# A change to a kernel

A Trainium2 kernel in raw Bass for eight cores. Each change is traced through the code before it is run; then its result is given, and at the end why.

## The inputs

From the reference program:

~~~python
D_MODEL = 1024
BATCH = 4
SEQ = 8192
DEPTH = 1
DEC_BATCH = 8
DEC_SEQ = 32
PAST_LEN = 4096
CHUNK = 64
D_MIX = D_MODEL
M_HEADS = 4
M_DIM = (D_MIX // 2) // M_HEADS
A_HEADS = 8
A_KV_HEADS = 2
A_GROUP = A_HEADS // A_KV_HEADS
A_DIM = (D_MIX // 2) // A_HEADS
WINDOW = 128
WIN_CHUNKS = WINDOW // CHUNK
D_FF = 4 * D_MODEL
EPS = 1e-6
M_W = M_HEADS * M_DIM
A_QW = A_HEADS * A_DIM
A_KW = A_KV_HEADS * A_DIM
SPLITS = (M_W, M_W, M_W, M_W, M_HEADS, M_HEADS, A_QW, A_KW, A_KW)
N_IN = sum(SPLITS)
def setup_inputs(seed: int = 0) -> dict:
    key = jax.random.key(seed)
    ks = jax.random.split(key, 24)
    f32 = jnp.float32
    wb = min(WINDOW, PAST_LEN)
    def nrm(k, shape, scale):
        return jax.random.normal(k, shape, f32) * scale
    b_i = nrm(ks[13], (DEPTH, M_HEADS), 0.1)
    b_f = jnp.linspace(3.0, 6.0, M_HEADS, dtype=f32)[None, :] + nrm(ks[14], (DEPTH, M_HEADS), 0.1)
    return {
        'x_prompt': nrm(ks[0], (BATCH, SEQ, D_MODEL), 1.0),
        'x_sample': nrm(ks[1], (DEC_BATCH, DEC_SEQ, D_MODEL), 1.0),
        'c_prompt': nrm(ks[2], (BATCH, D_MODEL), 1.0),
        'c_sample': nrm(ks[3], (DEC_BATCH, D_MODEL), 1.0),
        'cache_swa_k': nrm(ks[4], (DEPTH, DEC_BATCH, wb, A_KV_HEADS, A_DIM), 1.0),
        'cache_swa_v': nrm(ks[5], (DEPTH, DEC_BATCH, wb, A_KV_HEADS, A_DIM), 1.0),
        'state_mlstm_C': nrm(ks[6], (DEPTH, DEC_BATCH, M_HEADS, M_DIM, M_DIM), 0.1),
        'state_mlstm_n': nrm(ks[7], (DEPTH, DEC_BATCH, M_HEADS, M_DIM), 0.1),
        'state_mlstm_m': nrm(ks[8], (DEPTH, DEC_BATCH, M_HEADS), 1.0),
        'w_ada': nrm(ks[9], (DEPTH, D_MODEL, 6 * D_MODEL), 0.5 * D_MODEL ** -0.5),
        'b_ada': nrm(ks[10], (DEPTH, 6 * D_MODEL), 0.02),
        'g_norm1': 1.0 + nrm(ks[11], (DEPTH, D_MODEL), 0.02),
        'w_in': nrm(ks[12], (DEPTH, D_MODEL, N_IN), D_MODEL ** -0.5),
        'b_gates': jnp.concatenate([b_i, b_f], axis=-1),
        'g_q': 1.0 + nrm(ks[15], (DEPTH, A_DIM), 0.02),
        'g_k': 1.0 + nrm(ks[16], (DEPTH, A_DIM), 0.02),
        'sinks': nrm(ks[17], (DEPTH, A_HEADS), 0.5),
        'g_mlstm_out': 1.0 + nrm(ks[18], (DEPTH, M_HEADS, M_DIM), 0.02),
        'w_out': nrm(ks[19], (DEPTH, D_MIX, D_MODEL), D_MIX ** -0.5),
        'g_norm2': 1.0 + nrm(ks[20], (DEPTH, D_MODEL), 0.02),
        'w_up': nrm(ks[21], (DEPTH, D_MODEL, D_FF), D_MODEL ** -0.5),
        'w_down': nrm(ks[22], (DEPTH, D_FF, D_MODEL), D_FF ** -0.5),
    }
~~~

## The kernel

This version passes the check below. Parts that the changes do not touch are left out, as marked.

~~~python
import numpy as np
from contextlib import ExitStack
import concourse.bass as bass
import concourse.mybir as mybir
from concourse.bass_utils import run_bass_kernel_spmd
F32 = mybir.dt.float32
BF16 = mybir.dt.bfloat16
AF = mybir.ActivationFunctionType
ALU = mybir.AluOpType
AX = mybir.AxisListType
D = 1024
KC = 8
# ... lines 13 to 21 left out
def build_program(NM, NP):
    nc = bass.Bass("TRN2", target_bir_lowering=False)
    es = ExitStack()
    NPT, NMT = NP // 512, NM // 512
    NBLK = 4 * NMT
# ... lines 27 to 50 left out
    with es:
# ... lines 52 to 93 left out
        vsw = [sb("vsw%d" % i, [128, 2, 65], BF16) for i in range(5)]
# ... lines 95 to 156 left out
        def tensor_program(e):
# ... lines 158 to 257 left out
            def akvg(k):
                e.wait_ge(S("d_hg"), k + 1)
                rel = ("d_kn", 1 if k == 0 else 2) if k in (0, NBLK) else ("a_akv", 3 * (k + 1) + 3)
# ... lines 261 to 270 left out
            def gates_a(k):
                T = Tk(k)
                e.wait_ge(S("a_g"), 2 * k + 2)
                pb = ring(("gt", k), "d_gt", 10 * k + 10)
                e.matmul(pb[0:T, 0:4], lhsT=maskT[0:T, 0:T], rhs=lf[0:T, 0, :], start=True, stop=True)
                e.matmul(pb[0:4, 4:5], lhsT=lf[0:T, 0, :], rhs=ones_f[0:T, 0:1], start=True, stop=True).then_inc(S("p_nf"), 1)
# ... lines 277 to 336 left out
            def pv(k, kv):
# ... lines 338 to 342 left out
                for g in range(4):
                    for ti in range(2):
                        ks, Tb = (prev(k), 128) if ti == 0 else (slot(k), T)
                        i = e.matmul(pa[0:T, g * 65:(g + 1) * 65], lhsT=Pm[2 * kv + ti][0:Tb, g * 128:g * 128 + T], rhs=vsw[ks][0:Tb, kv, :], start=(ti == 0), stop=(ti == 1))
# ... lines 347 to 368 left out
            def ffn(k, x):
                u, groups = ffn_upto(k, x, pos)
                for kind, s in groups:
                    if kind == "up":
                        q = 16 * u + s // 4
                        if s == 0:
                            e.wait_ge(S("d_h2g"), u + 1)
                        if s % 4 == 0:
                            e.wait_ge(S("ld_fs%d" % (q % 2)), 16 * (q // 2 + 1))
                        pb = fring(("up", u, s), "a_re", 32 * u + s + 1)
                        for kc in range(KC):
                            i = e.matmul(pb, lhsT=fs[q % 2][:, kc, (s % 4) * 128:(s % 4 + 1) * 128], rhs=h2T[u % 2][:, kc, :], start=(kc == 0), stop=(kc == KC - 1))
                        i.then_inc(S("p_up"), 1)
                    elif kind == "ups":
                        if s == 0:
                            e.wait_ge(S("d_h2s"), 1)
                        pb = fring(("ups", s), "a_us", s + 1)
                        for m in range(4):
                            for kc in range(KC):
                                i = e.matmul(pb[:, m * TS:(m + 1) * TS], lhsT=fs[s % 2][:, kc, m * 128:(m + 1) * 128], rhs=h2s[:, kc, :], start=(kc == 0), stop=(kc == KC - 1))
                        i.then_inc(S("p_us"), 1)
                    elif kind == "dn":
                        c, g = divmod(s, 4)
                        q = 16 * u + 8 + c
                        if g == 0:
                            e.wait_ge(S("ld_fs%d" % (q % 2)), 16 * (q // 2 + 1))
                            pb = fring(("dn", u, c), "d_y", 8 * u + c + 1)
                        if c == 0:
                            e.wait_ge(S("d_sq"), 32 * u + 8 * g + 8)
                        pb = bank(place[("dn", u, c)])
                        w = fs[q % 2].rearrange("p a b -> p (a b)").rearrange("p (j n) -> p j n", n=128)
                        for j in range(8 * g, 8 * g + 8):
                            i = e.matmul(pb, lhsT=w[:, j, :], rhs=uT[:, j, :], start=(j == 0), stop=(j == 31))
                        if g == 3:
                            i.then_inc(S("p_dn"), 1)
                    else:
                        if s == 0:
                            e.wait_ge(S("d_us"), 8)
                        pb = fring(("dns", s), "d_ys", s + 1)
                        w = fs[s % 2].rearrange("p a b -> p (a b)").rearrange("p (j n) -> p j n", n=128)
                        for j in range(32):
                            i = e.matmul(pb[:, 0:TS], lhsT=w[:, j, :], rhs=uTs[:, j, :], start=(j == 0), stop=(j == 31))
                        i.then_inc(S("p_ds"), 1)
# ... lines 412 to 425 left out
                    if b == 3:
                        pgates_c(t)
                    if t + 1 < NPT:
                        n1(4 * t + 4 + b, 128)
                    if b == 1:
                        pgates_a(t)
                    if b == 2:
                        pgates_b(t)
                for b in range(4):
                    pkv(t, b, C_V, "pv4", "d_vp", "p_vp")
                if t == NPT - 2:
                    for j in range(4, 8):
                        mod(j)
            pstate(NPT - 1)
            tokmm(ring(("pkv", 0), "a_akv", 3), hTp[(NPT - 1) % 2][:, :, 384:512], C_AK, 256, 128).then_inc(S("p_pkv"), 1)
            kt(0, 128)
            kt(1, 128)
            n1(ni(0), TS)
            n1(ni(1), 128)
            akvg(0)
            gates_a(0)
            kt(2, TS)
            gates_b(0)
            gates_c(0)
            ring_state["pool"] = list(range(2, 8))
            ring_state["at"] = 0
            for k in range(NBLK + 6):
                main = k <= NBLK
                if k == 0:
                    e.wait_ge(S("ld_winb"), 16)
                if main:
                    aq(k)
                if 1 <= k <= NBLK + 1:
                    mt(k - 1)
                ffn(k, 1)
                if main:
                    qk(k, C_Q, "q", "a_q", "p_q")
                ffn(k, 2)
                if 1 <= k <= NBLK + 1:
                    if k == 1:
                        e.wait_ge(S("d_wout"), 1)
                    wo(k - 1, 0)
                if main:
                    qk(k, C_K, "k", "a_k", "p_k")
                ffn(k, 3)
                if 1 <= k <= NBLK + 1:
                    wo(k - 1, 1)
                ffn(k, 4)
                if main:
                    vv(k)
                    ffn(k, 5)
                    qtr(k)
                    scores(k)
                    ffn(k, 6)
                    oo(k)
                    ktr(k)
                    ffn(k, 7)
                    lg(k, 0)
                    if k + 2 <= NBLK:
                        n1(ni(k + 2), 128)
                    ffn(k, 8)
                    lg(k, 1)
                    state(k)
                    ffn(k, 9)
                    lg(k, 2)
                    num(k)
                    ffn(k, 10)
                    lg(k, 3)
                ffn(k, 11)
                if k == 0:
                    for j in range(8, 12):
                        mod(j)
                if k == 1:
                    e.wait_ge(S("d_dg"), KC)
                    pp = ring2(("ga1",), "d_fold", 1)
                    for c in range(KC):
                        i = e.matmul(pp[:, c // 4, (c % 4) * 128:(c % 4 + 1) * 128], lhsT=ones_f[:, :], rhs=sq[:, c, :], start=True, stop=True)
                    i.then_inc(S("p_ga1"), 1)
                if k < NBLK:
                    akvg(k + 1)
# ... lines 506 to 517 stand in the diff
                    ffn(k, 15)
                    gates_c(k + 1)
                ffn(k, 16)
        def scalar_program(e):
            last = {"sq": None}
            def act(out, in_, func, sem=None, **kw):
                i = e.activation(out=out, in_=in_, func=func, **kw)
                if sem is not None:
                    i.then_inc(S(sem), 1)
                return i
            def sq_free():
                if last["sq"] is not None:
                    e.wait_ge(S(last["sq"][0]), last["sq"][1])
            def sq1(i_, x, T):
                sq_free()
                act(sq[:, :, 0:T], x, AF.Square, "a_sq1")
                last["sq"] = ("d_r1", i_ + 1)
            def rstd1(i_, T):
                e.wait_ge(S("p_n1"), i_ + 1)
                act(rs1[:, 0:T], bank(place[("n1", i_)])[:, 0:T], AF.Ln, "a_rs1", scale=1.0 / D, bias=EPS)
                e.wait_ge(S("a_rs1"), 2 * i_ + 1)
                act(rs1[:, 0:T], rs1[:, 0:T], AF.Exp, "a_rs1", scale=-0.5)
            def sq2(k):
                T = Tk(k)
                e.wait_ge(S("d_x2"), 2 * k + 2)
                sq_free()
                act(sq[:, :, 0:T], x2v(k), AF.Square, "a_sq2")
                last["sq"] = ("d_r2", k + 1)
            def rstd2(k):
                T = Tk(k)
                e.wait_ge(S("p_n2"), k + 1)
                act(rs2[:, 0:T], bank(place[("n2", k)])[:, 0:T], AF.Ln, "a_rs2", scale=1.0 / D, bias=EPS)
                e.wait_ge(S("a_rs2"), 2 * k + 1)
                act(rs2[:, 0:T], rs2[:, 0:T], AF.Exp, "a_rs2", scale=-0.5)
            def px(t, b):
                return xr[t % 2][:, :, b * 128:(b + 1) * 128]
            def pre_sq(t, b):
                if b == 0:
                    e.wait_ge(S("ld_xr%d" % (t % 2)), 16 * (t // 2 + 1))
                sq1(4 * t + b, px(t, b), 128)
            def pre_pass(t):
                e.wait_ge(S("d_h1"), 4 * t + 4)
                if t == 0:
                    e.wait_ge(S("d_gam"), 1)
                for c in range(KC):
                    i = act(hTp[t % 2][:, c, :], hTp[t % 2][:, c, :], AF.Identity, scale=gam[:, 0, 0, c:c + 1], bias=modT[:, c, 0:1])
                i.then_inc(S("a_hgp"), 1)
            def pre_g(t):
                e.wait_ge(S("d_gtp"), 11 * t + 1)
                act(lf[:, :, :], gz[:, :, 4:8], AF.Exp, "a_gp", scale=-1.0)
                e.wait_ge(S("a_gp"), 2 * t + 1)
                act(lf[:, :, :], lf[:, :, :], AF.Ln, "a_gp", bias=1.0)
            def pre_k(t, b):
                e.wait_ge(S("p_kp4"), 4 * t + b + 1)
                act(Kp4[b], bank(place[("pk", t, b)]), AF.Copy, "a_kp4", scale=KSCALE)
            def pre_e(t):
                e.wait_ge(S("d_gtp"), 11 * t + 11)
                act(E[t % 2][:, :], G[:, :], AF.Exp, "a_ep")
            def akv(k, pkey, sem, n, sl, T):
                e.wait_ge(S(sem), n)
                p = bank(place[pkey])
                act(vsw[sl][0:T, :, 0:64], p[0:T, 128:256].rearrange("p (k d) -> p k d", d=64), AF.Copy, "a_akv")
                e.wait_ge(S("p_kt"), k + 2)
                act(knb[0:T, :, :, :], p[0:T, 0:128].rearrange("p (k d) -> p k d", d=64).unsqueeze(2).to_broadcast([T, 2, 2, 64]), AF.Copy, "a_akv")
                if k == 1:
                    e.wait_ge(S("kv_outs"), 32)
                act(knf[0:T, :], p[0:T, 0:128], AF.Square, "a_akv")
            def krs(k, sl, T):
                e.wait_ge(S("d_kr"), k + 2)
                act(rks[0:T, sl, :], rks[0:T, sl, :], AF.Ln, "a_krs", scale=1.0 / 64, bias=EPS)
                e.wait_ge(S("a_krs"), 2 * k + 3)
                act(rks[0:T, sl, :], rks[0:T, sl, :], AF.Exp, "a_krs", scale=-0.5)
            def kts(j, sl, T):
                e.wait_ge(S("p_kt"), j + 1)
                src = bank(place[("kt", j)]).bitcast(BF16)[:, 0:256].rearrange("p (k t) -> p k t", t=128)[:, :, 0:T]
                if j == 0:
                    act(kTs[sl][:, :, 0:T], src, AF.Copy, "a_kts")
                else:
                    act(kTs[sl][:, :, 0:T], src, AF.Identity, "a_kts", scale=gkp[:, 0:1])
            def gates_ln(k):
                T = Tk(k)
                e.wait_ge(S("d_gt"), 10 * k + 1)
                act(lf[0:T, 0, :], gz[0:T, 0, 4:8], AF.Exp, "a_g", scale=-1.0)
                e.wait_ge(S("a_g"), 2 * k + 1)
                act(lf[0:T, 0, :], lf[0:T, 0, :], AF.Ln, "a_g", bias=1.0)
# ... lines 603 to 670 left out
            def ffn(k, x):
                u, groups = ffn_upto(k, x, pos)
                for kind, s in groups:
                    if kind == "up":
                        e.wait_ge(S("p_up"), 32 * u + s + 1)
                        if u == 0 and s == 0:
                            e.wait_ge(S("st_outs"), 48)
                        act(uT[:, s, :], bank(place[("up", u, s)]), AF.Relu, "a_re")
                    elif kind == "ups":
                        e.wait_ge(S("p_us"), s + 1)
                        act(uTs[:, 4 * s:4 * s + 4, :], bank(place[("ups", s)])[:, 0:4 * TS].rearrange("p (m t) -> p m t", t=TS), AF.Relu, "a_us")
# ... lines 682 to 684 left out
            e.wait_ge(S("ld_ck"), 32)
            act(knb[:, :, :, :], knf[:, :].rearrange("p (k d) -> p k d", d=64).unsqueeze(2).to_broadcast([128, 2, 2, 64]), AF.Copy, "a_ckb")
            for b in range(4):
                pre_sq(0, b)
                rstd1(b, 128)
            pre_pass(0)
            for t in range(NPT):
                nxt = t + 1 < NPT
                pre_g(t)
                for b in range(4):
                    if nxt:
                        pre_sq(t + 1, b)
                    pre_k(t, b)
                    if nxt and b > 0:
                        rstd1(4 * t + 4 + b - 1, 128)
                    if b == 3:
                        pre_e(t)
                if nxt:
                    rstd1(4 * t + 7, 128)
                    pre_pass(t + 1)
            kts(0, 4, 128)
            akv(-1, ("pkv", 0), "p_pkv", 1, 0, 128)
            kts(1, 0, 128)
            krs(-1, 0, 128)
            e.wait_ge(S("ld_xs"), 16)
            sq1(ni(0), x1v(0), TS)
            rstd1(ni(0), TS)
            e.wait_ge(S("ld_xb1"), 16)
            sq1(ni(1), x1v(1), 128)
            rstd1(ni(1), 128)
            e.wait_ge(S("d_gt"), 1)
            akv(0, ("akv", 0), "p_akv", 1, 3, TS)
            gates_ln(0)
            krs(0, 3, TS)
            kts(2, 3, TS)
            gates_e(0)
            for k in range(NBLK + 6):
                main = k <= NBLK
                end = 1 <= k <= NBLK + 1
                if main:
                    cbf(k)
                    aq_sq(k)
                if end:
                    mt(k - 1)
                ffn(k, 1)
                if main:
                    aq_rs(k)
                    qk(k, "q", qT, "p_q", "a_q", 1.0)
                ffn(k, 2)
                if main:
                    qk(k, "k", kT, "p_k", "a_k", KSCALE)
                ffn(k, 3)
                if k + 2 <= NBLK:
                    e.wait_ge(S("ld_xb%d" % (k % 2)), 16 * ((k + 2 + 1) // 2))
                    sq1(ni(k + 2), x1v(k + 2), 128)
                ffn(k, 4)
                ffn(k, 5)
                if end:
                    sq2(k - 1)
                ffn(k, 6)
                if main:
                    gate_exp(k)
                    kp(k)
                ffn(k, 7)
                if main:
                    ex(k, 0)
                if k + 2 <= NBLK:
                    rstd1(ni(k + 2), 128)
                ffn(k, 8)
                if main:
                    gate_sig(k)
                    ex(k, 1)
                ffn(k, 9)
                if main:
                    ex(k, 2)
                    ssq(k)
                ffn(k, 10)
                if main:
                    ex(k, 3)
                    fac(k)
# ... lines 765 to 772 stand in the diff
                ffn(k, 13)
                if k < NBLK:
                    krs(k + 1, slot(k + 1), 128)
                    kts(k + 3, slot(k + 1), 128)
                ffn(k, 14)
                ffn(k, 15)
                if k < NBLK:
                    gates_e(k + 1)
                if k == 1:
                    last["sq"] = ("p_ga1", 1)
                ffn(k, 16)
        def vector_program(e):
            def tt(out, a, b, op, sem=None):
                i = e.tensor_tensor(out=out, in0=a, in1=b, op=op)
                if sem is not None:
                    i.then_inc(S(sem), 1)
            def ts(out, a, s1, op, sem=None, s2=None, op1=None):
                i = e.tensor_scalar(out=out, in0=a, scalar1=s1, scalar2=s2, op0=op) if op1 is None else e.tensor_scalar(out=out, in0=a, scalar1=s1, scalar2=s2, op0=op, op1=op1)
                if sem is not None:
                    i.then_inc(S(sem), 1)
            def stt(out, a, s, b, op0, op1, sem=None):
                i = e.scalar_tensor_tensor(out=out, in0=a, scalar=s, in1=b, op0=op0, op1=op1)
                if sem is not None:
                    i.then_inc(S(sem), 1)
            def cp(out, a, sem=None):
                i = e.tensor_copy(out=out, in_=a)
                if sem is not None:
                    i.then_inc(S(sem), 1)
            def red(out, a, op, sem):
                e.tensor_reduce(out=out, in_=a, axis=AX.X, op=op).then_inc(S(sem), 1)
            def r1(i_, T):
                e.wait_ge(S("a_sq1"), i_ + 1)
                if i_ > 0:
                    e.wait_ge(S("d_h1"), i_)
                red(rs1[:, 0:T], sq[:, :, 0:T].rearrange("p c t -> p t c"), ALU.add, "d_r1")
            def h1(i_, x, dst, T):
                e.wait_ge(S("a_rs1"), 2 * i_ + 2)
                tt(dst, x, rs1[:, 0:T].unsqueeze(1).to_broadcast([128, KC, T]), ALU.mult, "d_h1")
            def mod_add(j):
                e.wait_ge(S("p_mod"), j + 1)
                tt(modT[:, 4 * j:4 * j + 4, :], bank(place[("mod", j)])[:, 0:8].rearrange("p (j r) -> p j r", r=2), badaT[:, 4 * j:4 * j + 4].unsqueeze(2).to_broadcast([128, 4, 2]), ALU.add, "d_mod")
            def gammas(n, gT, sc0):
                for r in range(2):
                    stt(gam[:, n, r, :], modT[:, sc0:sc0 + 8, r], 1.0, gT[:], ALU.add, ALU.mult, "d_gam" if r == 1 else None)
            def px(t, b):
                return xr[t % 2][:, :, b * 128:(b + 1) * 128]
            def pre_h(t, b):
                if b == 0 and t >= 2:
                    e.wait_ge(S("p_vp"), 4 * t - 4)
                h1(4 * t + b, px(t, b), hTp[t % 2][:, :, b * 128:(b + 1) * 128], 128)
            def pre_z(t):
                e.wait_ge(S("p_z"), t + 1)
                tt(gz[:, :, :], bank(place[("z", t)])[:, 0:32].rearrange("p (b g) -> p b g", g=8), bgb[:, :].unsqueeze(1).to_broadcast([128, 4, 8]), ALU.add, "d_gtp")
            def pre_nf(t):
                e.wait_ge(S("p_nfp"), t + 1)
                g0 = pairs[place[("gtp", t)]][:, 0, :]
                cp(A12[:, 16:32], g0[:, 0:16], "d_gtp")
                e.wait_ge(S("d_gtp"), 11 * t + 2)
                tt(A12[:, 0:16].rearrange("p (b h) -> p b h", h=4), gz[:, :, 0:4], A12[:, 16:32].rearrange("p (b h) -> p b h", h=4), ALU.add, "d_gtp")
            def pre_m(t):
                e.wait_ge(S("p_atp"), t + 1)
                pp = pairs[place[("gtp", t)]]
                red(bm[:, :], pp[0:4, 1, :], ALU.max, "d_gtp")
                e.wait_ge(S("d_gtp"), 11 * t + 4)
                tt(M4[:, :], bm[:, :], mu[:, :], ALU.max, "d_gtp")
                e.wait_ge(S("d_gtp"), 11 * t + 5)
                ts(RH[:, 0:4], ident_f[0:4, 0:4], M4[:, 0:1], ALU.mult, "d_gtp")
                ts(RH[:, 4:8], ident_f[0:4, 0:4], mu[:, 0:1], ALU.mult, "d_gtp")
                e.wait_ge(S("d_gtp"), 11 * t + 7)
                tt(mu[:, :], M4[:, :], pp[0:4, 0, 16:17], ALU.subtract, "d_gtp")
            def pre_g(t):
                e.wait_ge(S("p_mbp"), t + 1)
                cp(MB[:, :], pairs[place[("gtp", t)]][:, 0, 256:264], "d_gtp")
                e.wait_ge(S("d_gtp"), 11 * t + 9)
                tt(G[:, 0:16].rearrange("p (b h) -> p b h", h=4), A12[:, 0:16].rearrange("p (b h) -> p b h", h=4), MB[:, 0:4].unsqueeze(1).to_broadcast([128, 4, 4]), ALU.subtract, "d_gtp")
                tt(G[:, 16:20], MB[:, 4:8], MB[:, 0:4], ALU.subtract, "d_gtp")
            def pre_v(t, b):
                if b == 0:
                    e.wait_ge(S("a_ep"), t + 1)
                e.wait_ge(S("p_vp"), 4 * t + b + 1)
# ... lines 853 to 888 left out
            def gates_nf(k):
                T = Tk(k)
                e.wait_ge(S("p_nf"), k + 1)
                g = bank(place[("gt", k)])
                cp(A12[0:T, 4:8], g[0:T, 0:4], "d_gt")
                e.wait_ge(S("d_gt"), 10 * k + 2)
                tt(A12[0:T, 0:4], gz[0:T, 0, 0:4], A12[0:T, 4:8], ALU.add, "d_gt")
# ... lines 896 to 985 left out
            def pvn(k):
                T = Tk(k)
                for kv in range(2):
                    e.wait_ge(S("p_pv"), 2 * k + kv + 1)
                    pav = bank(place[("pv", k, kv)])[0:T, 0:260].rearrange("p (g v) -> p g v", v=65)
                    s3 = st3[0:T, 4 * kv:4 * kv + 4]
                    tt(s3, pav[:, :, 64], esink[0:T, kv * 4:(kv + 1) * 4], ALU.add, "d_pd")
                    e.wait_ge(S("d_pd"), 4 * k + 2 * kv + 1)
                    e.reciprocal(out=s3, in_=s3).then_inc(S("d_pd"), 1)
                    e.wait_ge(S("d_pd"), 4 * k + 2 * kv + 2)
                    tt(mixB[0:T, kv * 256:(kv + 1) * 256].rearrange("p (g d) -> p g d", d=64), pav[:, :, 0:64], s3.unsqueeze(2).to_broadcast([T, 4, 64]), ALU.mult, "d_mw")
# ... lines 997 to 1036 left out
            def ffn(k, x):
                u, groups = ffn_upto(k, x, pos)
                for kind, s in groups:
                    if kind == "up":
                        e.wait_ge(S("a_re"), 32 * u + s + 1)
                        tt(uT[:, s, :], uT[:, s, :], uT[:, s, :], ALU.mult, "d_sq")
                    elif kind == "ups":
                        e.wait_ge(S("a_us"), s + 1)
                        tt(uTs[:, 4 * s:4 * s + 4, :], uTs[:, 4 * s:4 * s + 4, :], uTs[:, 4 * s:4 * s + 4, :], ALU.mult, "d_us")
                    elif kind == "dn" and s % 4 == 3:
                        c = s // 4
                        e.wait_ge(S("p_dn"), 8 * u + c + 1)
                        if u == 0 and c == 0:
                            e.wait_ge(S("d_mod"), 12)
                        if c == 0:
                            e.wait_ge(S("d_x2"), 2 * (4 * u + 4) + 2)
                        xv = xr[u % 2][:, c, :]
                        stt(xv, bank(place[("dn", u, c)]), modT[:, 40 + c, 0:1], xv, ALU.mult, ALU.add, "d_y")
                    elif kind == "dns":
                        e.wait_ge(S("p_ds"), s + 1)
                        stt(xrs[:, s, :], bank(place[("dns", s)])[:, 0:TS], modT[:, 40 + s, 1:2], xrs[:, s, :], ALU.mult, ALU.add, "d_ys")
# ... lines 1058 to 1061 left out
            for i in range(5):
                e.memset(vsw[i][:], 1.0)
# ... lines 1064 to 1074 left out
            cp(vsw[4][:, :, 0:64], vf[:, :].rearrange("p (k d) -> p k d", d=64), "d_vs")
# ... lines 1076 to 1119 left out
            ts(vsw[0][:], vsw[0][:], flag[:, 0:1], ALU.mult, "d_flag")
            r1(ni(0), TS)
            e.wait_ge(S("ld_xs"), 16)
            h1(ni(0), x1v(0), hTk(0), TS)
            hg(0)
            r1(ni(1), 128)
            h1(ni(1), x1v(1), hTk(1), 128)
            hg(1)
            gates_z(0)
            gates_nf(0)
            gates_m(0)
            gates_g(0)
            kr(0, TS, 3)
            kv_keep(0, TS, 3)
            e.wait_ge(S("d_flag"), 3)
            for k in range(NBLK + 6):
                main = k <= NBLK
                end = 1 <= k <= NBLK + 1
                if main:
                    cr(k)
                    aq_red(k)
                ffn(k, 1)
                if main:
                    aq_norm(k)
                ffn(k, 2)
                if end:
                    x2(k - 1, 0)
                ffn(k, 3)
                if end:
                    x2(k - 1, 1)
                ffn(k, 4)
                if main:
                    vprime(k)
                if k + 2 <= NBLK:
                    r1(ni(k + 2), 128)
                ffn(k, 5)
                if main:
                    qts(k)
                    mask(k)
                ffn(k, 6)
                if end:
                    r2(k - 1)
                ffn(k, 7)
                if main:
                    pm(k, 0)
                if k + 2 <= NBLK:
                    e.wait_ge(S("p_o"), k + 1)
                    h1(ni(k + 2), x1v(k + 2), hTk(k + 2), 128)
                ffn(k, 8)
                if main:
                    pm(k, 1)
                    chat(k)
                ffn(k, 9)
                if main:
                    pm(k, 2)
                    den(k)
                ffn(k, 10)
                if main:
                    pm(k, 3)
                    mix(k)
                ffn(k, 11)
                if k == 0:
                    for j in range(8, 12):
                        mod_add(j)
                    e.wait_ge(S("d_mod"), 10)
                    gammas(1, gn2T, 32)
                    e.wait_ge(S("d_chat"), 1)
                    cp(nvec[:], ChatS[:, :, 128], "d_nv")
                    e.wait_ge(S("ld_wout"), 16)
                    for h in range(4):
                        ts(wout[:, h, :], wout[:, h, :], gmo[:, h:h + 1], ALU.mult, "d_wout" if h == 3 else None)
                if k == 1:
                    e.wait_ge(S("d_r2"), 1)
                    e.wait_ge(S("d_ssr"), 2)
                    for c in range(KC):
                        ts(sq[:, c, :], ident_f[:, :], modT[:, 16 + c, 0:1], ALU.mult, "d_dg")
                if k < NBLK:
                    gates_z(k + 1)
                if k + 2 <= NBLK:
                    hg(k + 2)
                if k < NBLK:
                    kr(k + 1, 128, slot(k + 1))
# ... lines 1202 to 1220 stand in the diff
                ffn(k, 15)
                if k < NBLK:
                    gates_g(k + 1)
                if k + 1 == NBLK:
                    kv_keep(NBLK, 128, slot(NBLK))
                ffn(k, 16)
                if k == NBLK:
                    e.wait_ge(S("st_outs"), 48)
                    e.wait_ge(S("d_chat"), NBLK + 1)
                    cp(nvec[:], Chat[:, :, 128], "d_nv")
        def gpsimd_program(e):
            def load_wa(j):
                if j >= 4:
                    e.wait_ge(S("p_mod"), j - 3)
                e.dma_start(out=wa[j % 4][:], in_=wada_d[j]).then_inc(S("ld_wa%d" % (j % 4)), 16)
            for j in range(4):
                load_wa(j)
            e.dma_start(out=win[:, :, 0:NA], in_=wina_d).then_inc(S("ld_wina"), 16)
            e.dma_start(out=win[:, :, NA:NIN], in_=winb_d).then_inc(S("ld_winb"), 16)
            e.dma_start(out=wout[:], in_=wout_d).then_inc(S("ld_wout"), 16)
            e.dma_start(out=tblA[:], in_=tblA_d).then_inc(S("ld_tbl"), 16)
            e.dma_start(out=tblB[:], in_=tblB_d).then_inc(S("ld_tbl"), 16)
            for j in range(4, 12):
                load_wa(j)
            for i in range(8):
                e.dma_start(out=wup_s[i], in_=wup_d[i]).then_inc(S("scr_u"), 16)
            for i in range(8):
                e.dma_start(out=wdn_s[i], in_=wdn_d[i]).then_inc(S("scr_d"), 16)
            e.dma_start(out=oks_d[0:128 - TS, :], in_=ck_d[TS:128, :]).then_inc(S("cc_out"), 16)
            e.dma_start(out=ovs_d[0:128 - TS, :], in_=cv_d[TS:128, :]).then_inc(S("cc_out"), 16)
            e.wait_ge(S("d_kn"), 1)
            e.dma_start(out=oks_d[128 - TS:128, :], in_=knf[0:TS, :]).then_inc(S("kv_outs"), 16)
            e.dma_start(out=ovs_d[128 - TS:128, :], in_=vf[0:TS, :]).then_inc(S("kv_outs"), 16)
            e.wait_ge(S("d_chat"), 1)
            e.dma_start(out=oCs_d.rearrange("h d v -> d h v"), in_=ChatS[:, :, 0:128]).then_inc(S("st_outs"), 16)
            e.dma_start(out=oms_d, in_=muS[:]).then_inc(S("st_outs"), 16)
            e.wait_ge(S("d_nv"), 1)
            e.dma_start(out=ons_d, in_=nvec[:]).then_inc(S("st_outs"), 16)
            for u in range(NMT):
                if u == NMT - 1:
                    e.wait_ge(S("d_kn"), 2)
                    e.dma_start(out=okp_d, in_=knf[:, :]).then_inc(S("kv_outp"), 16)
                    e.dma_start(out=ovp_d, in_=vf[:, :]).then_inc(S("kv_outp"), 16)
                    e.wait_ge(S("d_nv"), 2)
                    e.dma_start(out=oCp_d.rearrange("h d v -> d h v"), in_=Chat[:, :, 0:128]).then_inc(S("st_outp"), 16)
                    e.dma_start(out=omp_d, in_=mu[:]).then_inc(S("st_outp"), 16)
                    e.dma_start(out=onp_d, in_=nvec[:]).then_inc(S("st_outp"), 16)
                for c in range(KC):
                    e.wait_ge(S("d_y"), 8 * u + c + 1)
                    e.dma_start(out=ym_d[u, c], in_=xr[u % 2][:, c, :]).then_inc(S("st_ya" if c < 4 else "st_yb"), 16)
                    if c == 7 and u == 0:
                        e.wait_ge(S("d_ys"), 8)
                        e.dma_start(out=ys_d, in_=xrs[:]).then_inc(S("st_ys"), 16)
                if u + 2 < NMT:
                    e.wait_ge(S("st_ya"), 64 * (u + 1))
                    e.dma_start(out=xr[u % 2][:, 0:4, :], in_=xm_d[u + 2, :, 0:4, :]).then_inc(S("ld_xm%d" % (u % 2)), 16)
                    e.wait_ge(S("st_yb"), 64 * (u + 1))
                    e.dma_start(out=xr[u % 2][:, 4:8, :], in_=xm_d[u + 2, :, 4:8, :]).then_inc(S("ld_xm%d" % (u % 2)), 16)
            e.wait_ge(S("st_ya"), 64 * NMT)
            e.wait_ge(S("st_yb"), 64 * NMT)
            e.wait_ge(S("st_ys"), 16)
            e.wait_ge(S("cc_out"), 32)
            e.wait_ge(S("kv_outs"), 32)
            e.wait_ge(S("kv_outp"), 32)
            e.wait_ge(S("st_outs"), 48)
            e.wait_ge(S("st_outp"), 48)
        def sync_program(e):
            for dst, src in ((cT, cT_d), (ident_f, ident_d), (maskT, maskT_d), (flag, flag_d), (badaT, badaT_d), (gn1T, gn1T_d), (gn2T, gn2T_d),
                             (bgb, bg_d), (gq8, gq_d), (gkp, gk_d), (gkt, gkt_d), (esink, sinks_d), (gmo, gmo_d), (muS, stm_d), (nvec, stnT_d)):
                e.dma_start(out=dst[:], in_=src).then_inc(S("ld_c"), 16)
            e.dma_start(out=knf[:], in_=ck_d).then_inc(S("ld_ck"), 16)
            e.dma_start(out=vf[:], in_=cv_d).then_inc(S("ld_ck"), 16)
            for t in range(min(2, NPT)):
                e.dma_start(out=xr[t % 2][:], in_=xp_d[t]).then_inc(S("ld_xr%d" % (t % 2)), 16)
            e.dma_start(out=ChatS[:, :, 0:128], in_=stC_d.rearrange("h d v -> d h v")).then_inc(S("ld_st"), 16)
            e.dma_start(out=xrs[:], in_=xs_d).then_inc(S("ld_xs"), 16)
            def load_xb(k):
                if k >= 3:
                    e.wait_ge(S("d_h1"), ni(k - 2) + 1)
                b = (k - 1) % 4
# ... lines 1301 to 1323 left out
            for k in range(NBLK + 6):
                if k + 3 <= NBLK:
# ... lines 1326 to 1439 left out
~~~

## The check

Each version is built for the chip and then run in the instruction-level simulator with its race detector on. The run must end, and the outputs must be finite and agree with the reference within bounds. A version can fail by a data race, a semaphore race, a deadlock, NaN or inf, wrong values, a read of memory that it has not written, or a refusal by the build. The simulator fills memory that was never written with NaN and refuses most reads of bytes that still belong to an earlier tile.

## Change 1, to the kernel above

~~~diff
--- before.py
+++ after.py
@@ -506,12 +506,13 @@
                 if 1 <= k <= NBLK + 1:
                     n2(k - 1)
                 ffn(k, 12)
+                if k < NBLK:
+                    gates_a(k + 1)
                 if main:
                     pv(k, 0)
                     pv(k, 1)
                 ffn(k, 13)
                 if k < NBLK:
-                    gates_a(k + 1)
                     kt(k + 3, 128)
                     ffn(k, 14)
                     gates_b(k + 1)
@@ -765,8 +766,8 @@
                 ffn(k, 11)
                 if k < NBLK:
                     e.wait_ge(S("d_gt"), 10 * (k + 1) + 1)
+                    gates_ln(k + 1)
                     akv(k + 1, ("akv", k + 1), "p_akv", k + 2, slot(k + 1), 128)
-                    gates_ln(k + 1)
                 if end:
                     rstd2(k - 1)
                 ffn(k, 12)
@@ -1202,19 +1203,19 @@
                 if end:
                     h2(k - 1)
                 ffn(k, 12)
-                if main:
-                    pvn(k)
-                    if k == 2:
-                        e.memset(vsw[0][:, :, 64:65], 1.0)
                 if k == 1:
                     e.wait_ge(S("p_ga1"), 1)
                     pp = pairs[place[("ga1",)]]
                     for kc in range(KC):
                         for n in range(2):
                             tt(wout[:, kc, n * 512:(n + 1) * 512], wout[:, kc, n * 512:(n + 1) * 512], pp[:, n, :], ALU.mult, "d_fold" if (kc, n) == (KC - 1, 1) else None)
-                ffn(k, 13)
                 if k < NBLK:
                     gates_nf(k + 1)
+                if main:
+                    pvn(k)
+                    if k == 2:
+                        e.memset(vsw[0][:, :, 64:65], 1.0)
+                ffn(k, 13)
                 ffn(k, 14)
                 if k < NBLK:
                     gates_m(k + 1)
~~~

### Trace

1. Hunks in order.
 - PE: `gates_a(k + 1)` moves from after `ffn(k, 13)` to before `pv(k, 0)`. It touches the ring order of banks 2 to 7, `lf`, `a_g` and `p_nf`.
 - ACT: `gates_ln(k + 1)` moves ahead of `akv(k + 1, ...)`. It touches `lf`, `a_g`, `vsw`, `knb`, `knf` and `a_akv`.
 - DVE: `pvn(k)` and its `k == 2` memset move behind the `k == 1` fold and `gates_nf(k + 1)`, and `ffn(k, 13)` moves behind them. It touches `A12`, `st3`, `mixB`, `wout`, `d_gt`, `d_pd`, `d_mw` and `d_fold`.

2. Can the gate chain close into a cycle? For k=0, DVE runs `gates_z(1)` after `ffn(0, 11)`, which should bring `d_gt` to 11. ACT waits `10 * (k + 1) + 1` = 11, then writes `lf` twice, so `a_g` goes from 2 to 4. PE waits `2 * k + 2` for argument 1, which is 4. DVE then waits `p_nf` at 2. PE has issued `akvg(1)` and `n2` before this, and neither follows `pv`. A middle trip, k=5, gives `d_gt` 61, `a_g` 14 and `p_nf` 7. At k=NBLK-1 the argument is NBLK; at k=NBLK all three are skipped. No edge returns from `pv` or `pvn` to the gates.

3. Is `lf` overwritten too early? `gates_ln(k+1)` waits for `gates_z(k+1)` on DVE, which follows `gates_nf(k)` and its wait `S("p_nf"), k + 1`. That increment sits on the last matmul of `gates_a(k)`, and the Trainium skill (TensorE) says matmuls complete in program order. Both reads of `lf` are finished. The middle wait `a_g` at `2 * k + 1` still separates Exp from Ln.

4. Did the old order make `a_g` stand for a finished `akv`? It did: once `gates_a(k+1)` had passed, `vsw[slot(k+1)]` and `knb` were written. That implication is gone. The next PE reader is `kt(k + 3, 128)`, whose body is left out. In the prologue, however, `kt(1, 128)` consumes `akv(-1)` before any `gates_a` has run, so an `a_g` wait cannot be what protects it. On DVE, `kr(k+1)` precedes both old and new positions of `gates_nf`, so it never leaned on `p_nf` either.

5. Does ACT still stay out of the `akv` bank while DVE reads it? The line `e.wait_ge(S("d_gt"), 10 * (k + 1) + 1)` remains in front of both calls. It also keeps `knf` from being rewritten before the earlier `kr`, and `S("p_kt"), k + 2` inside `akv` still guards `knb`. For k=0, `akv(1)` needs `p_kt` 3, supplied by `kt(2, TS)` in the prologue.

6. PSUM ring, pool `range(2, 8)`. The body of `ring` is left out; round-robin is taken from its `at` state. At the tail the order is now akv, n2, gt, pv0, pv1, kt, instead of akv, n2, pv0, pv1, gt, kt. If `fring` uses banks 0 and 1 (left out), gt is followed by three allocations before `gates_c`, short of a wrap of six. The next iteration's users may wait on gt where they waited on pv; both releases come from DVE work of iteration k.

7. The tight trip is k=1: `ring2` takes two banks for ga1, then akv, n2, gt and pv0 fill the pool, so pv1 can need `d_fold` 1. The fold waits `p_ga1` only, and now precedes `pvn(1)` on DVE. Had it stayed after `pvn(1)`, pv1 and the fold would have locked; its new place prevents that. At k=0, four `mod` banks precede; `mod_add` frees them before this part of DVE.

8. `A12`: `gates_nf(k+1)` passes only `pvn(k)` and `ffn(k, 13)`, and neither names `A12` or `gz`. The DVE counts within `d_gt` keep their order, as do those of `d_pd` and `d_mw`. The gt bank is read by `cp` while PE writes the pv banks, which are different banks while gt is unreleased.

9. Memset at k=2 still follows `pvn(2)`, hence every `pv(1)` and `pv(2)` read. It writes column 64 whereas ACT writes `0:64`. `pvn` still precedes the next DVE `pm`, so that `pm` does not overwrite `Pm` under `pv`.

10. ffn order: PE has `ffn(k, 12)`, gates, pv, `ffn(k, 13)`; DVE now has the same sequence, and ACT runs 12 then 13 without waiting on `pvn`. No cycle appears.

11. The riskiest new access is PE reading `knb` in `kt(k+3)` without the incidental `a_g` order; the prologue call `kt(1, 128)` shows that it needs its own wait. The other risk, ring exhaustion, is met by the fold's new position. The forecast is a pass, with residual doubt over unseen `kt` and `fring`.

Verdict before the run: it passes the check (chance of passing: 86 in 100).

### Result

The version passed the check. It also gave the right result on a Trainium2 chip.

## Why change 1 passed

A near version deadlocked:

~~~text
DeadlockException: Deadlock detected!
simulate(): machine quiescent with 5 timeline(s) still parked — deadlock:
  Core 0: PE waits for DVE, DVE waits for PE.
  Core 0: PE is stuck at I-2262 (EventSemaphore, just before kernel.py:346): d_fold (Sem174) is 0 and must be >= 1. DVE I-20255 (TensorTensor, kernel.py:787) would add 1, but comes 22 instructions after I-20233, where DVE is stuck.
  Core 0: DVE is stuck at I-20233 (EventSemaphore, just before kernel.py:787): p_pv (Sem163) is 3 and must be >= 4. PE I-2270 (Matmult, kernel.py:346) would add 1, but comes 8 instructions after I-2262, where PE is stuck; 62 more instructions would add to it.
[cut]
~~~

From that version to this one:

~~~diff
--- before.py
+++ after.py
@@ -1204,10 +1204,4 @@
                     h2(k - 1)
                 ffn(k, 12)
-                if k < NBLK:
-                    gates_nf(k + 1)
-                if main:
-                    pvn(k)
-                    if k == 2:
-                        e.memset(vsw[0][:, :, 64:65], 1.0)
                 if k == 1:
                     e.wait_ge(S("p_ga1"), 1)
@@ -1216,4 +1210,10 @@
                         for n in range(2):
                             tt(wout[:, kc, n * 512:(n + 1) * 512], wout[:, kc, n * 512:(n + 1) * 512], pp[:, n, :], ALU.mult, "d_fold" if (kc, n) == (KC - 1, 1) else None)
+                if k < NBLK:
+                    gates_nf(k + 1)
+                if main:
+                    pvn(k)
+                    if k == 2:
+                        e.memset(vsw[0][:, :, 64:65], 1.0)
                 ffn(k, 13)
                 ffn(k, 14)
~~~

The case is decided at k = 1 by ring order on PE against program order on DVE, a rule of the code. `ring2` takes two banks for `("ga1",)`; then `akvg(2)`, `n2(0)`, `gates_a(2)` and `pv(1, 0)` use four more of `range(2, 8)`. The seventh, `pv(1, 1)`, reuses a ga1 bank and needs `d_fold` at 1. The body of `ring` is not printed, but the message confirms that wait.

Here the fold stands before `pvn(1)` and waits only `S("p_ga1"), 1`, which PE has already issued, so `d_fold` arrives.

The near version ran `pvn(1)` before the fold. Its message shows DVE waiting for `p_pv` to reach 4, which is `2 * k + kv + 1` for k = 1, kv = 1, while PE waits for `d_fold` to reach 1 eight instructions before the matmul that would give it: the eight matmuls of `pv(1, 1)`. The `d_fold` increment comes 22 instructions behind the stuck DVE wait.

In the kernel before the change, `pv(1, 1)` was the sixth bank and fitted; `gates_a(2)` took the seventh, and DVE reached the fold without needing it.

The trace in hindsight. Step 7 decided it: its count of two ga1 banks plus four is right, and the near version's run bears out its "pv1 and the fold would have locked".

Step 2 is false at k = 0 in "PE has issued `akvg(1)` and `n2` before this": `n2` runs only if `1 <= k`. Step 8 is false in "passes only `pvn(k)` and `ffn(k, 13)`": `gates_nf` also passes the `k == 2` memset of `vsw[0]`, which it does not touch.

Steps 4 and 6 lean on left-out bodies: `kt`'s wait is inferred from the prologue, and `ring` is taken as round-robin. The pass settles both doubts for the simulator; the chip result was right too.

To carry over. When an allocation moves earlier in a PSUM bank ring, recount which later one first reuses a held bank, and check that the other engine's release does not sit behind a wait on that same matmul.
